# A change to a kernel

A Trainium2 kernel in Tile. Each change is traced through the code before it is run; then its result is given, and at the end why.

## The inputs

From the reference program:

~~~python
D_MODEL = 1024
BATCH = 1
SEQ = 256
DEPTH = 1
HEAD_DIM = 64
A_Q_HEADS = 8
A_KV_HEADS = 2
A_GROUP = A_Q_HEADS // A_KV_HEADS
B_HEADS = 4
B_V_DIM = 2 * HEAD_DIM
A_Q = A_Q_HEADS * HEAD_DIM
A_KV = A_KV_HEADS * HEAD_DIM
B_QK = B_HEADS * 2 * HEAD_DIM
B_V = B_HEADS * B_V_DIM
MIX_WIDTH = A_Q + B_V
IN_WIDTH = A_Q + 2 * A_KV + 2 * B_QK + B_V
D_FF = 4 * D_MODEL
GRID_W = 64
ROPE_THETA = 10000.0
REL_BUCKETS = 32
REL_MAX_DIST = 128
Q_BLOCK = 128
EPS = 1e-6
D_FF_2 = 2816
MLSTM_HEADS = 4
MLSTM_DQK = 128
MLSTM_DV = 256
MLSTM_CHUNK = 64
CONV_WIDTH = 4
FOX_HEADS = 16
FOX_DH = 64
FOX_BLOCK = 128
N_MOD = 9
MLSTM_QK = MLSTM_HEADS * MLSTM_DQK
MLSTM_V = MLSTM_HEADS * MLSTM_DV
FOX_W = FOX_HEADS * FOX_DH
MIX_SPLITS = (MLSTM_QK, MLSTM_QK, MLSTM_V, MLSTM_V, MLSTM_HEADS, MLSTM_HEADS, FOX_W, FOX_W, FOX_W, FOX_HEADS, D_MODEL, D_MODEL)
MIX_WIDTH_2 = 2 * MLSTM_QK + 2 * MLSTM_V + 2 * MLSTM_HEADS + 3 * FOX_W + FOX_HEADS + 2 * D_MODEL
def setup_inputs(seed=0):
    out = dict(first_inputs(seed))
    for name, value in second_inputs(seed + 1).items():
        if name != "x":
            out[name + "_2"] = value
    return out
def setup_inputs(seed=0):
    import zlib
    import numpy as np
    out = dict(_drawn_inputs(seed))
    spreads = {}
    factors = {'a_q_norm_g': 8.0,
     'a_k_norm_g': 8.0,
     'lambda_k1': 187.904,
     'lambda_q2': 7.536,
     'lambda_k2': 8.0,
     'b_ada_2': 6.011,
     'ffn1_norm_g_2': 8.0,
     'mix_norm_g_2': 8.0,
     'conv_w_2': 19.656,
     'conv_b_2': 200.0,
     'mlstm_norm_g_2': 55.491,
     'fox_q_norm_g_2': 8.0,
     'fox_k_norm_g_2': 8.0,
     'ffn2_norm_g_2': 8.0,
     'lambda_q1': 64.0}
    for name, (base, spread) in spreads.items():
        noise = np.random.default_rng([zlib.crc32(name.encode()), seed]).standard_normal(out[name].shape)
        drawn = base * np.exp(spread * noise) if base else spread * noise
        out[name] = __import__('jax').numpy.asarray(drawn.astype(out[name].dtype))
    for name, factor in factors.items():
        out[name] = (out[name] * factor).astype(out[name].dtype)
    return out
~~~

## The kernel

This version passes the check below. Parts that the changes do not touch are left out, as marked.

~~~python
import math
from collections import deque
from contextlib import ExitStack
import numpy as np
import concourse.bass as bass
import concourse.tile as tile
from concourse import bass_isa, mybir
from concourse._compat import with_exitstack
F32 = mybir.dt.float32
F32R = mybir.dt.float32r
BF16 = mybir.dt.bfloat16
AF = mybir.ActivationFunctionType
# ... lines 13 to 17 left out
P = 128
D = 1024
S = 256
FF2 = 2816
LAM0 = 0.8 - 0.6 * math.exp(0.0)
def constants():
# ... lines 24 to 32 left out
    onehot = np.zeros((32, 512), np.float32)
    onehot[bucket, np.arange(512)] = 1.0
    i = np.arange(P)
    ident = np.eye(P, dtype=np.float32)
# ... lines 37 to 42 left out
    packed = np.concatenate([mask_q, np.ascontiguousarray(mask_q.T), sel], axis=1)
    rope = np.concatenate([rope_c[:P], rope_c[P:], rope_s[:P], rope_s[P:]], axis=1)
    return {"ident": ident, "packed": np.ascontiguousarray(packed), "rope": np.ascontiguousarray(rope), "onehot": onehot}
def layout(a):
# ... lines 47 to 54 left out
    rows.append(np.concatenate([b, zero(b, P - N_GATE)], axis=-1))
    row = [a[n] for n in ("a_q_norm_g", "a_k_norm_g", "lambda_q1", "lambda_k1", "lambda_q2", "lambda_k2")]
    return {
        "rows": np.concatenate(rows, axis=0),
        "row": np.concatenate(row, axis=1),
        "gate_w": np.ascontiguousarray(apart(a["w_mix_2"])[0]),
# ... lines 61 to 63 left out
N_GATE = 68
C_MQ, C_MT, C_SEL, C_WIDTH = 0, 128, 256, 288
C_RC, C_RS = 0, 128
class Stream:
# ... lines 68 to 71 left out
        self.raw = {}
        self.out = {}
        self.n_load = self.n_split = 0
        self.live = 0
# ... lines 76 to 81 left out
            r = self.pool.tile([P, 2, 512], F32, tag="raw", name=f"raw{self.n_load}", bufs=self.RAW)
# ... lines 83 to 85 left out
    def split_to(self, i):
        nc = self.nc
        while self.n_split < min(i, len(self.items)):
            j = self.n_split
            w, k, c0, n, use, eng, room = self.items[j]
            if use is None and room is None and self.live == self.HL:
# ... lines 92 to 94 left out
            if use is not None:
                use(r, k, c0, n)
            else:
                if room is None:
                    hi = self.pool.tile([P, 2, 512], F32R, tag="hi", name=f"hi{j}", bufs=self.HL)
                    lo = self.pool.tile([P, 2, 512], F32R, tag="lo", name=f"lo{j}", bufs=self.HL)
                    self.live += 1
                else:
                    hi, lo = room()
                nc.scalar.activation(hi[:, :, :n], r[:, :, :n], AF.Copy)
                getattr(nc, eng).tensor_tensor(lo[:, :, :n], r[:, :, :n], hi[:, :, :n].bitcast(F32), ALU.subtract)
                self.out[j] = (hi, lo)
            self.n_split += 1
        self.load_to(self.n_split + self.RAW)
    def need(self, items):
        self.split_to(items[-1] + 1)
        assert self.n_split > items[-1]
    def done(self, items):
        for i in items:
            del self.out[i]
            if self.items[i][6] is None:
                self.live -= 1
@with_exitstack
def body(ctx: ExitStack, tc: tile.TileContext, a: dict, out: bass.AP):
    nc = tc.nc
    W = {k: v[0] for k, v in a.items() if k in _INS and k != "rel_bias"}
    const = ctx.enter_context(tc.tile_pool(name="const", bufs=1))
    wp = ctx.enter_context(tc.tile_pool(name="wp", bufs=1))
    big = ctx.enter_context(tc.tile_pool(name="big", bufs=10))
    modp = ctx.enter_context(tc.tile_pool(name="modp", bufs=4))
    scr = ctx.enter_context(tc.tile_pool(name="scr", bufs=3))
    sml = ctx.enter_context(tc.tile_pool(name="sml", bufs=4))
    dram = ctx.enter_context(tc.tile_pool(name="dram", bufs=1, space=bass.MemoryType.DRAM))
    phase = ExitStack()
    ph = phase.enter_context(tc.tile_pool(name="phase1", bufs=1))
    psum = ctx.enter_context(tc.tile_pool(name="psum", bufs=1, space=PSUM))
    count, in_phase1 = [0, 0], [True]
    def bank(tag, bufs, dt=F32):
        return psum.tile([P, 512], dt, tag=tag, name=tag, bufs=bufs)
    def acc():
        count[0] += 1
        return bank("flex", 1) if not in_phase1[0] and count[0] % 4 == 0 else bank("acc", 3)
    def aux(dt=F32):
        count[1] += 1
        return bank("flex", 1, dt) if in_phase1[0] and count[1] % 5 == 0 else bank("aux", 4, dt)
    def bigt(shape, dt=F32, name="big"):
        return big.tile(shape, dt, tag="big", name=name)
    def s512(name="s512", bufs=7):
        return scr.tile([P, 512], F32, tag="s512", name=name, bufs=bufs)
    def small(n, name="small"):
        return sml.tile([P, n], F32, tag=f"small{n}", name=name, bufs=6)
    def table(name):
        return tc.keep_in_program_order(nc.scalar.preload_act_table_set(name)).ins
    EXP, SILU, SIGM = "natural_log_exp_and_others", "silu_and_others", "sigmoid_and_others"
    table(EXP)
    x = const.tile([P, 2, D], F32, name="x")
    rows = s512("rows")[:, :P]
    nc.sync.dma_start(rows[:N_ROWS, :], a["rows"])
    ident = const.tile([P, P], F32, name="ident")
    nc.sync.dma_start(ident, a["ident"])
    ones = const.tile([P, P], F32, name="ones")
    nc.gpsimd.memset(ones, 1.0)
    psr = aux()
    for _ in range(7):
        nc.tensor.matmul(psr[:, :P], ones, ones, start=True, stop=True)
    for half in range(2):
        nc.sync.dma_start(x[:, 0, half * 512 : (half + 1) * 512], W["x"][0:P, half * 512 : (half + 1) * 512])
    def bcast(name):
        g = modp.tile([P, D], F32, tag="gB", name=name, bufs=1)
        nc.sync.dma_start(g, W[name].partition_broadcast(P))
        return g
    st = Stream(nc, wp)
    def chunk_items(w, k0, k1, c0, n, pool=(), rooms={}):
        return [st.add(w, k, c0, n, None, "gpsimd" if (k - k0) // 2 in pool else "vector", rooms.get(k)) for k in range(k0, k1, 2)]
    mha = const.tile([P, 16], F32, name="mha")
    nc.vector.memset(mha, -0.5)
    epsc = const.tile([P, 1], F32, name="epsc")
# ... lines 172 to 174 left out
    def rsqn(out_, in_, n, eps=None):
        nc.scalar.activation(out_, in_, AF.Ln, bias=epsc if eps is None else eps)
        nc.scalar.activation(out_, out_, AF.Exp, scale=-0.5)
        q = small(8, "newton")[:, :n]
        nc.vector.scalar_tensor_tensor(q, in_, EPS if eps is None else eps, out_, ALU.add, ALU.mult)
        nc.vector.scalar_tensor_tensor(q, q, -0.5, out_, ALU.mult, ALU.mult)
        nc.vector.scalar_tensor_tensor(out_, q, 1.5, out_, ALU.add, ALU.mult)
    def block(ps, xh, xl, k0, items, t, n, first, last, done=None, c0=0):
# ... lines 183 to 193 left out
        if done is None:
# ... lines 195 to 197 left out
    def operand(name, blocks=8):
        return [bigt([P, 4, 2, S], F32R, name) for _ in range(0, blocks, 4)]
# ... lines 200 to 243 left out
    def halves(dst, ps):
        for b in range(2):
            v = dst[:, b * S : (b + 1) * S]
            nc.scalar.activation(v, ps[b][:, S:], AF.Copy)
            nc.vector.tensor_tensor(v, v, ps[b][:, :S], ALU.add)
    def hl(src, X, k0):
        dh, dl = [X[k0 // 4][:, k0 % 4 : k0 % 4 + 2, i, :] for i in range(2)]
        v = src.rearrange("p (b q) -> p b q", b=2)
        nc.scalar.activation(dh, v, AF.Copy)
        nc.vector.tensor_tensor(dl, v, dh.bitcast(F32), ALU.subtract)
# ... lines 254 to 283 left out
    def fill(n=1):
        for _ in range(n):
            while filler:
                try:
                    next(filler[0])
                    break
                except StopIteration:
                    filler.popleft()
    def drain():
        while filler:
            fill()
    def to_hl(src, X, k0, t, nb=4, g=None):
        ps = aux()
        for b in range(nb):
            nc.tensor.transpose(ps[:, b * P : (b + 1) * P], src[:, b * P : (b + 1) * P], ident)
        v = ps[:, : nb * P].rearrange("p (b q) -> p b q", q=P)
        dh, dl = [X[k0 // 4][:, k0 % 4 : k0 % 4 + nb, i, t * P : (t + 1) * P] for i in range(2)]
        if g is None:
            nc.scalar.activation(dh, v, AF.Copy)
            nc.vector.tensor_tensor(dl, v, dh.bitcast(F32), ALU.subtract)
        else:
            nc.scalar.activation(dh, v, AF.Identity, bias=0.0, scale=g)
            nc.vector.scalar_tensor_tensor(dl, v, g, dh.bitcast(F32), ALU.mult, ALU.subtract)
    ssq = {}
    def sumsq(t, half):
        if half == 0:
            ssq[t] = small(2, "ssq")
        junk = s512("junk")
        nc.scalar.activation(junk, x[:, t, half * 512 : (half + 1) * 512], AF.Square, scale=1.0 / 32.0, accum_out=ssq[t][:, half : half + 1])
    def var_of(t):
        v = small(1, "var")
        nc.vector.tensor_scalar(v, ssq[t][:, 0:1], ssq[t][:, 1:2], EPS, ALU.add, ALU.add)
        return v
    def rstd_of(t):
        v = var_of(t)
        r = small(1, "rstd")
        rsq(r, v, 1)
        return r
    us = {}
    def xgain(t, half, g):
        us[t, half] = s512("u")
        c = slice(half * 512, (half + 1) * 512)
        nc.vector.tensor_tensor(us[t, half], x[:, t, c], g[:, c], ALU.mult)
    def xnorm(t, sh, X):
        r = rstd_of(t)
        for half in range(2):
            nc.vector.scalar_tensor_tensor(us[t, half], us[t, half], r, sh[:, half * 512 : (half + 1) * 512], ALU.mult, ALU.add)
        def pe():
            for half in range(2):
                to_hl(us[t, half], X, 4 * half, t)
        return pe
    def gained(t, half, g, X):
        ps = aux()
        for b in range(4):
            nc.tensor.transpose(ps[:, b * P : (b + 1) * P], x[:, t, (4 * half + b) * P : (4 * half + b + 1) * P], ident)
        dh, dl = [X[half][:, :, i, t * P : (t + 1) * P] for i in range(2)]
        for b in range(4):
# ... lines 341 to 358 stand in the diff
            r[:, :nh].unsqueeze(2).to_broadcast([P, nh, hd]),
            ALU.mult,
        )
    w_in = W["w_in"]
    mod = {}
    accs = {}
    def ada_items(m):
        def use(r, k, c0, n):
            o = c0 - m * D
            if k == 0 and o == 0:
                accs[m] = modp.tile([P, D], F32, tag="mod", name=f"macc{m}")
                nc.gpsimd.memset(accs[m], 0.0)
                nc.sync.dma_start(accs[m][0:1, :], W["b_ada_2"][m * D : (m + 1) * D].unsqueeze(0))
            for j in range(2):
                v = accs[m][:, o : o + n]
                p = s512("p")[:, :n]
                nc.scalar.activation(p, r[:, j, :n], AF.Identity, bias=0.0, scale=sc[:, k + j : k + j + 1])
                nc.gpsimd.tensor_tensor(v, v, p, ALU.add)
            if k == 6 and o + n == D:
                mod[m] = modp.tile([P, D], F32, tag="mod", name=f"mod{m}")
                nc.gpsimd.partition_all_reduce(mod[m], accs[m], P, bass_isa.ReduceOp.add)
                if m % 3 == 1:
                    g = bcast(("ffn1_norm_g_2", "mix_norm_g_2", "ffn2_norm_g_2")[m // 3])
                    nc.vector.scalar_tensor_tensor(mod[m], mod[m], 1.0, g, ALU.add, ALU.mult)
        return [(W["w_ada_2"], k, m * D + o, 512, use) for k in range(0, 8, 2) for o in (0, 512)]
    def add_ada(lst, n):
        for _ in range(n):
            if lst:
                st.add(*lst.pop(0))
    def spread(lst, w):
        t, n = sum(w), len(lst)
        at = iter([n * sum(w[: i + 1]) // t for i in range(len(w))])
# ... lines 391 to 397 stand in the diff
    def room_big():
        r = bigt([P, 2, 2, 512], F32R, "wbig")
        return r[:, 0], r[:, 1]
    def room_ph():
        r = ph.tile([P, 2, 2, 512], F32R, name="wph")
        return r[:, 0], r[:, 1]
    it_wo = []
    for kh, rooms in ((0, [room_big, room_big, room_ph]), (4, [])):
        it_wo.append([])
        for n in range(2):
            own = {k: rooms.pop(0) for k in (kh, kh + 2) if rooms}
            it_wo[-1].append(chunk_items(W["w_out"], kh, kh + 4, n * 512, 512, (), own))
        add_ada(ada, 1)
    def down_items(w, groups, last, nxt, n_rooms):
        its = []
        for k0, k1 in groups:
            its.append((k0, []))
            for n in range(2):
                its[-1][1].append(chunk_items(w, k0, k1, n * 512, 512))
                nxt()
        free = [room_big] * n_rooms
        fin = []
        for n in range(2):
            fin.append(chunk_items(w, *last, n * 512, 512, (), {k: free.pop() for k in range(*last, 2) if free}))
        return its, (last[0], fin)
    def ffn_items(w_i, w_o, nxt):
        its = []
# ... lines 425 to 432 left out
    it_up = []
    nxt = spread(ada, (0, 0, 0, 2, 2, 2, 2, 2, 2, 2, 2, 2, 0, 0))
    for c in range(8):
        it_up.append(chunk_items(W["w_up"], 0, 8, c * 512, 512))
        nxt()
    it_dn = down_items(W["w_down"], ((0, 8), (8, 16), (16, 26)), (26, 32), nxt, 6)
    it_f1i, it_f1o = ffn_items(W["ffn1_w_in_2"], W["ffn1_w_out_2"], spread(ada_items(3) + ada_items(4), (0, 0, 1, 1, 1, 1, 1, 1, 1, 1, 1, 1, 3, 3, 0, 0)))
    nxt = spread(ada_items(5) + ada_items(6) + ada_items(7), (0, 0, 1, 1, 1, 2, 1, 2, 1, 2, 1, 2, 1, 2, 1, 2, 4))
    it_mix = {}
    for nm, c0, cs in (
        ("vm", 1024, 2), ("qm", 0, 1), ("km", 512, 1), ("qf", 3080, 2), ("kf", 4104, 2), ("vf", 5128, 2),
        ("om", 2048, 2), ("gb", 7192, 2), ("ga", 6168, 2),
    ):
        it_mix[nm] = []
        for c in range(cs):
            it_mix[nm].append(chunk_items(W["w_mix_2"], 0, 8, c0 + c * 512, 512, (1, 3)))
            nxt()
    it_bb, it_ba = [], []
    for its, w in ((it_bb, "w_branch_b_2"), (it_ba, "w_branch_a_2")):
        for n in range(2):
            its.append(chunk_items(W[w], 0, 8, n * 512, 512))
            if w[-3] == "b" and n == 1:
                nxt()
    it_wo2, free = [], [room_big] * 2
    for n in range(2):
# ... lines 458 to 463 stand in the diff
    X = operand("X")
    xv = views(X)
    nc.tensor.transpose(psr[:, :N_ROWS], rows[:N_ROWS, :], ident[:N_ROWS, :N_ROWS])
    cols = const.tile([P, N_ROWS], F32, name="cols")
    nc.vector.tensor_copy(cols, psr[:, :N_ROWS])
    for t in range(2):
        for half in range(2):
            gained(t, half, R_GA, X)
        st.split_to(2 * t + 2)
    r1, e1 = const.tile([P, 2], F32, name="r1"), const.tile([P, 2], F32, name="e1")
    for t in range(2):
        for half in range(2):
            sumsq(t, half)
# ... lines 477 to 482 stand in the diff
    gbq, fqg, gbk = gq8[:, 0:1], gq8[:, 1:9], cols[:, R_BK : R_BK + 1]
    gsub = const.tile([P, 1], F32, name="gsub")
    nc.vector.tensor_scalar(gsub, cols[:, R_SUB : R_SUB + 1], 1.0 - LAM0, None, ALU.mult)
    def col(r, i):
        return cols[:, r + i : r + i + 1]
    row = s512("row")[:, :N_ROW]
    nc.sync.dma_start(row, a["row"][0].partition_broadcast(P))
    rope_t = s512("rope_t")[:, :256]
    nc.sync.dma_start(rope_t, a["rope"])
    gq = row[:, O_AQ:O_LAM].rearrange("p (w d) -> p w d", w=2)
    rc = ph.tile([P, 2, 2, 64], F32, name="rc")
    rs = ph.tile([P, 2, 2, 64], F32, name="rs")
# ... lines 495 to 501 stand in the diff
            for dst, o, g in ((rc, C_RC, gq), (rs, C_RS, gsw)):
                nc.vector.scalar_tensor_tensor(
                    dst[:, t, w, :], rope_t[:, o + t * 64 : o + (t + 1) * 64], f, g[:, w, :], ALU.mult, ALU.mult
                )
    nlam = const.tile([P, 1], F32, name="nlam")
    lt = ph.tile([P, 2, 64], F32, name="lt")
    ls = const.tile([P, 2], F32, name="ls")
    lv = row[:, O_LAM:N_ROW].rearrange("p (a b d) -> p a b d", a=2, b=2)
    nc.vector.tensor_tensor(lt, lv[:, :, 0, :], lv[:, :, 1, :], ALU.mult)
    nc.vector.tensor_reduce(ls, lt, AX, ALU.add)
    nc.scalar.activation(ls, ls, AF.Exp)
    nc.vector.tensor_scalar(nlam, ls[:, 1:2], ls[:, 0:1], LAM0, ALU.subtract, ALU.subtract)
    va = ph.tile([P, 2, P], F32, name="va")
    kaT = ph.tile([P, S], F32, name="kaT")
    def rope(nrm, t, w, nh, dst):
        n = nh * 64
        m1, m2 = s512("m1"), s512("m2")
        c = rc[:, t, w, :].unsqueeze(1).to_broadcast([P, nh, 64])
        nc.vector.tensor_tensor(m1[:, :n].rearrange("p (h d) -> p h d", d=64), nrm, c, ALU.mult)
        nv = nrm.rearrange("p h (a b c) -> p h a b c", a=2, b=2)
        mv = m2[:, :n].rearrange("p (h a b c) -> p h a b c", a=2, b=2, c=16)
        sv = rs[:, t, w, :].rearrange("p (a b c) -> p a b c", a=2, b=2)
        for b in range(2):
            s_ = sv[:, :, b, :].unsqueeze(1).to_broadcast([P, nh, 2, 16])
            nc.vector.tensor_tensor(mv[:, :, :, b, :], nv[:, :, :, 1 - b, :], s_, ALU.mult)
        g = dst.shape[1]
        nc.vector.tensor_tensor(
            dst, m1[:, :n].rearrange("p (g j d) -> p g j d", g=g, d=64), m2[:, :n].rearrange("p (g j d) -> p g j d", g=g, d=64), ALU.add
        )
    def ev_kava(t, ps):
        nc.scalar.activation(va[:, t, :], ps[:, 128:256], AF.Identity, bias=0.0, scale=r1[:, t : t + 1])
        kn, kr = s512("kn"), s512("kr")
        head_norm(ps[:, :128], 2, 64, kn[:, :128], eps=e1[:, t : t + 1])
        rope(kn[:, :128].rearrange("p (h d) -> p h d", d=64), t, 1, 2, kr[:, :128].rearrange("p (g j d) -> p g j d", g=1, d=64))
        def pe():
            p2 = aux()
            nc.tensor.transpose(p2[:, :P], kr[:, :P], ident)
# ... lines 539 to 551 stand in the diff
                nc.tensor.transpose(p2[:, b * P : (b + 1) * P], qr[:, b * P : (b + 1) * P], ident)
            nc.scalar.activation(qaT[:, :, t * P : (t + 1) * P], p2.rearrange("p (b q) -> p b q", q=P), AF.Copy)
        later.append(pe)
    kbT = bigt([P, 4, S], F32, "kbT")
    qbT = bigt([P, 4, S], F32, "qbT")
    vb = bigt([P, 2, 512], F32, "vb")
    def ev_b(dst, g):
        def f(t, ps):
            kn = s512("kn")
            head_norm(ps, 8, 64, kn, eps=e1[:, t : t + 1])
            def pe():
                p2 = acc()
                for b in range(4):
                    nc.tensor.transpose(p2[:, b * P : (b + 1) * P], kn[:, b * P : (b + 1) * P], ident)
                nc.scalar.activation(
                    dst[:, :, t * P : (t + 1) * P], p2.rearrange("p (b q) -> p b q", q=P), AF.Identity, bias=0.0, scale=g
                )
            later.append(pe)
        return f
    def ev_vb(t, ps):
        nc.scalar.activation(vb[:, t, :], ps, AF.Identity, bias=0.0, scale=r1[:, t : t + 1])
    MX = operand("MX")
    mv = views(MX)
    def pipelined(units, stages):
        n, m = len(units), len(stages)
        for i in range(n + m - 1):
            for s in range(m):
                u = i - s
                if 0 <= u < n:
                    stages[s](units[u])
            fill()
    def gqa():
        pv, rec, ex, exT = {}, {}, {}, {}
        def scores(u):
            qt, jp, g = u
            if jp == g == 0:
                rec[qt] = small(8, "rec")
            ps = aux()
            for i in range(2):
                nc.tensor.matmul(
                    ps[:, i * S : (i + 1) * S], qaT[g * 64 : (g + 1) * 64, 2 * jp + i, qt * P : (qt + 1) * P],
                    kaT[g * 64 : (g + 1) * 64, :], start=True, stop=True,
# ... lines 594 to 603 stand in the diff
            e = ex.pop(u)
            p2 = aux()
            for b in range(4):
                nc.tensor.transpose(p2[:, b * P : (b + 1) * P], e[:, b * P : (b + 1) * P], ident)
            eT = s512("eT")
            nc.scalar.activation(eT, p2, AF.Copy)
            exT[u] = eT
        def pvs(u):
            qt, jp, g = u
            if jp == g == 0:
                pv[qt] = acc()
            eT = exT.pop(u)
            for i in range(2):
                h = 4 * g + 2 * jp + i
                for kt in range(2):
                    nc.tensor.matmul(
                        pv[qt][:, h * 64 : (h + 1) * 64], eT[:, (2 * i + kt) * P : (2 * i + kt + 1) * P], va[:, kt, g * 64 : (g + 1) * 64],
                        start=kt == 0, stop=kt == 1,
                    )
            if jp == g == 1:
                oa = s512("oa")
                nc.vector.tensor_tensor(
                    oa.rearrange("p (h d) -> p h d", d=64), pv[qt].rearrange("p (h d) -> p h d", d=64),
                    rec[qt].unsqueeze(2).to_broadcast([P, 8, 64]), ALU.mult,
                )
                fill()
                to_hl(oa, MX, 0, qt)
        return scores, trans, pvs
    def diff():
        pv, at, atT, rec = {}, {}, {}, {}
        def scores(u):
            qt, hp = u
            if hp == 0:
                rec[qt] = small(8, "recb")
            s = []
            nm, sm, rr = small(4, "nm"), small(4, "sm"), small(4, "rr")
            for c in range(2):
                ps = aux()
                for i in range(2):
                    h = 2 * hp + i
                    nc.tensor.matmul(
                        ps[:, i * S : (i + 1) * S], qbT[c * 64 : (c + 1) * 64, h, qt * P : (qt + 1) * P],
                        kbT[c * 64 : (c + 1) * 64, h, :], start=True, stop=True,
                    )
                s.append(s512("s"))
                nc.vector.tensor_tensor(
                    s[c].rearrange("p (h k) -> p h k", h=2), ps.rearrange("p (h k) -> p h k", h=2),
                    bias[:, 2 * hp : 2 * hp + 2, qt, :], ALU.add,
                )
                nc.vector.tensor_reduce(nm[:, 2 * c : 2 * c + 2], s[c].rearrange("p (h k) -> p h k", h=2), AX, ALU.max, negate=True)
                for i in range(2):
                    z = 2 * c + i
                    nc.scalar.activation(
                        s[c][:, i * S : (i + 1) * S], s[c][:, i * S : (i + 1) * S], AF.Exp, bias=nm[:, z : z + 1], accum_out=sm[:, z : z + 1]
                    )
            nc.vector.reciprocal(rr[:, 2:4], sm[:, 2:4])
            nc.vector.scalar_tensor_tensor(rr[:, 0:2], rr[:, 2:4], nlam, sm[:, 0:2], ALU.mult, ALU.mult)
            for i in range(2):
                v = slice(i * S, (i + 1) * S)
                nc.vector.scalar_tensor_tensor(s[0][:, v], s[1][:, v], rr[:, i : i + 1], s[0][:, v], ALU.mult, ALU.add)
            nc.vector.scalar_tensor_tensor(rec[qt][:, 2 * hp : 2 * hp + 2], sm[:, 0:2], EPS, sm[:, 0:2], ALU.mult, ALU.mult)
            at[u] = s[0]
        def trans(u):
            att = at.pop(u)
            p2 = aux()
            for b in range(4):
                nc.tensor.transpose(p2[:, b * P : (b + 1) * P], att[:, b * P : (b + 1) * P], ident)
            aT = s512("aT")
            nc.scalar.activation(aT, p2, AF.Copy)
            atT[u] = aT
        def pvs(u):
            qt, hp = u
            if hp == 0:
                pv[qt] = bank("flex", 1)
            aT = atT.pop(u)
            for i in range(2):
                h = 2 * hp + i
                for kt in range(2):
                    nc.tensor.matmul(
                        pv[qt][:, h * P : (h + 1) * P], aT[:, (2 * i + kt) * P : (2 * i + kt + 1) * P], vb[:, kt, h * P : (h + 1) * P],
                        start=kt == 0, stop=kt == 1,
                    )
            if hp == 1:
                ob = s512("ob")
                head_norm(pv[qt], 4, P, ob, each=rec[qt])
                fill()
                to_hl(ob, MX, 4, qt, g=gsub)
# ... lines 691 to 731 stand in the diff
    nc.vector.tensor_scalar(sc, sc, 1.0, None, ALU.add)
    nc.vector.reciprocal(sc, sc)
    nc.vector.tensor_tensor(sc, sc, c8, ALU.mult)
    ready = set()
    def named(nm, xv):
        yield from chunk(xv, it_c[nm], 512, evs[nm])
        ready.add(nm)
    for nm in ("kb", "qb", "vb"):
        filler.append(named(nm, xv))
    def have(*nms):
        if not ready.issuperset(nms):
            while not ready.issuperset(nms):
                fill()
            flush()
    wo_ps = {}
    def wout_q(t, kh):
        for n in range(2):
            if kh == 0:
                wo_ps[n, t] = acc()
            st.need(it_wo[kh][n])
            block(wo_ps[n, t], *mv, 4 * kh, it_wo[kh][n], t, 512, kh == 0, kh == 1)
            if kh == 1:
                ev_wo(n, t, wo_ps[n, t])
            yield
    r2 = const.tile([P, 2], F32, name="r2")
    def ev_res(n, t, ps):
        c = slice(n * 512, (n + 1) * 512)
        nc.vector.tensor_tensor(x[:, t, c], ps, x[:, t, c], ALU.add)
        sumsq(t, n)
    X = operand("X")
    def ev_wo(n, t, ps):
        ev_res(n, t, ps)
        gained(t, n, R_GM, X)
        if n == 1:
            nc.vector.reciprocal(r2[:, t : t + 1], var_of(t))
    gqa_stages, gqa_units = gqa(), [(qt, jp, g) for qt in range(2) for jp in range(2) for g in range(2)]
    diff_stages, diff_units = diff(), [(qt, hp) for qt in range(2) for hp in range(2)]
    units = [(gqa_stages, u, (), 0) for u in gqa_units] + [(diff_stages, u, ("kb", "qb"), 1) for u in diff_units]
    def step(i, stages, u, needs, kh):
        if i == 0:
            have(*needs)
        if i == 2 and kh == 1:
            have("vb")
# ... lines 775 to 781 stand in the diff
            if 0 <= i - j < len(units):
                step(j, *units[i - j])
        fill()
    drain()
    flush()
    phase.close()
    in_phase1[0] = False
    xv = views(X)
    U = operand("U", 32)
    Xu = X
    def ev_up(c):
        def f(t, ps):
            r = s512("r")
            nc.scalar.activation(r, ps, AF.Relu)
            nc.scalar.activation(r, r, AF.Square)
            later.append(lambda: to_hl(r, U, 4 * c, t))
        return f
    def ev_upx(c):
        def f(h, ps):
            r = s512("r")
            halves(r, ps)
            if c < 7:
                nc.scalar.activation(r, r, AF.Relu)
                nc.vector.tensor_tensor(r, r, r, ALU.mult)
            else:
                nc.vector.scalar_tensor_tensor(r, r, 0.0, r, ALU.max, ALU.mult)
# ... lines 808 to 813 stand in the diff
        pss = {}
        for g, (k0, items) in enumerate(its):
            for n in range(2):
                st.need(items[n])
                for t in range(2):
                    if g == 0:
                        pss[n, t] = acc()
                    block(pss[n, t], *uv, k0, items[n], t, 512, g == 0, fine and n == t == 1 and g == len(its) - 1)
                    if g == n == 0:
                        flush()
                    if t == 0:
                        st.split_to(items[n][-1] + 5)
        k0, items = last
        st.need(items[0] + items[1])
        for t in range(2):
            for n in range(2):
                if fine and n == t == 1:
                    evac(n, t, pss[n, t], store=False)
                    for c0 in (0, S):
                        ps = aux()
                        block(ps, *uv, k0, items[n], t, c0 + S, True, True, c0 == S, c0)
                        evac(n, t, ps, c0, c0 + S)
                    continue
                if n == t == 1:
                    norm(0)
                block(pss[n, t], *uv, k0, items[n], t, 512, False, True)
# ... lines 840 to 851 left out
    def ev_gated(m, f, last):
        def ev(n, t, ps, c0=0, c1=512, store=True):
            c = slice(n * 512 + c0, n * 512 + c1)
            d = s512("d")[:, c0:c1]
# ... lines 856 to 870 left out
    def ffn_(its_in, its_out, xv, m, last):
# ... lines 872 to 874 left out
        def ev_a(n):
            def f(t, ps):
                s_[t] = s512("silu")
# ... lines 878 to 885 left out
        def ev_ax(h, ps):
            s_[h] = s512("silu")
            halves(s_[h], ps)
            nc.scalar.activation(s_[h], s_[h], AF.Silu)
        def ev_bx(c):
            def f(h, ps):
                u = s512("u")
# ... lines 893 to 908 left out
    ph = ctx.enter_context(tc.tile_pool(name="phase2", bufs=1))
    g_ml = ph.tile([P, D], F32, name="g_ml")
    nc.sync.dma_start(g_ml, W["mlstm_norm_g_2"].rearrange("h d -> (h d)").partition_broadcast(P))
    ones_s = ph.tile([N_GATE, S], F32, name="ones_s")
# ... lines 913 to 915 left out
    def biased(c0, n=512):
        b = ph.tile([P, 512], F32, tag="bb", name="bb", bufs=2)
        nc.sync.dma_start(b[:, :n], b_mix[c0 : c0 + n].partition_broadcast(P))
        return b
    vm = bigt([P, 2, 4, 257], F32, "vm")
# ... lines 921 to 929 left out
    gps = aux()[:N_GATE]
    for k in range(8):
        x2 = X[k // 4][:, k % 4]
        def both():
            nc.tensor.matmul(gps, gateh[:, k], x2.rearrange("p a q -> p (a q)"), start=k == 0, stop=k == 7)
        if k < 7:
            both()
        nc.tensor.matmul(gps[:, :S], gatel[:, k], x2[:, 0, :], start=False, stop=False)
        if k == 7:
            both()
    gt, gl, gf, gm = [s512(n)[:N_GATE] for n in ("gt", "gl", "gf", "gm")]
    nc.scalar.activation(gt[:, :S], gps[:, S:], AF.Identity, bias=cols[:N_GATE, R_GB : R_GB + 1], scale=1.0)
# ... lines 942 to 944 left out
    tc.keep_in_program_order(nc.scalar.activation(gl[:, :S], gl[:, :S], AF.Exp))
    tc.keep_in_program_order(nc.scalar.activation(gl[:, :S], gl[:, :S], AF.Ln, bias=ones[:N_GATE, 0:1]))
    silu_set = table(SILU)
    nc.vector.scalar_tensor_tensor(gl[:, :S], gt[:, :S], 0.0, gl[:, :S], ALU.min, ALU.subtract)
    FA = ph.tile([P, 2, 2, 4], F32, name="FA")
    eM = FA[:, :, 1, :]
    FMP = ph.tile([96, 2, 384], BF16, name="FMP")
# ... lines 952 to 956 left out
    nc.vector.tensor_tensor(gf[i4, :S], gt[i4, :S], gm[i4, S:], ALU.subtract)
# ... lines 958 to 960 left out
    def gates_pe():
        ps = aux()
        for t in range(2):
            nc.tensor.transpose(ps[:, t * 96 : t * 96 + N_GATE], gf[:, t * P : (t + 1) * P], ident[:N_GATE, :N_GATE])
        v = ps[:, :192].rearrange("p (t g c) -> p t g c", t=2, g=3)
        nc.vector.tensor_copy(FA, v[:, :, 1:3, 0:4])
    def gate_parts():
        v = lambda w: w[0:16, :].rearrange("p (a q) -> p a q", a=2)
        src = v(gf)
        res = v(s512("r16"))
        b = ph.tile([16, 2, S], BF16, name="b16")
        nc.vector.tensor_copy(FMP[0:16, :, :S], src)
        nc.vector.tensor_tensor(res, src, FMP[0:16, :, :S], ALU.subtract)
        nc.vector.tensor_copy(b, res)
        nc.vector.tensor_copy(FMP[32:48, :, :S], b)
        nc.vector.tensor_tensor(res, res, b, ALU.subtract)
# ... lines 977 to 980 left out
    qkm = bigt([P, 8, S], F32, "qkm")
    def conv(blk, ps):
        z, y = s512("z"), s512("y")
        nc.gpsimd.memset(z[:, 0:3], 0.0)
        nc.scalar.activation(z[:, 3:259], ps[:, :S], AF.Identity, bias=col(R_MIX, blk), scale=1.0)
# ... lines 986 to 1014 left out
    nc.scalar.activation(eM, eM, AF.Exp, scale=-1.0)
    def ev_plain(dst, c, c0):
        b = biased(c0 + c * 512)
        def f(t, ps):
            nc.vector.tensor_tensor(dst[:, t, c * 512 : (c + 1) * 512], ps, b, ALU.add)
        return f
    qfT, kfT, vf = bigt([P, 8, S], F32, "qfT"), bigt([P, 8, S], F32, "kfT"), bigt([P, 2, D], F32, "vf")
    def ev_f(dst, c, c0, gain):
        b = biased(c0 + c * 512)
        def f(t, ps):
            z = s512("z")
            nc.vector.tensor_tensor(z, ps, b, ALU.add)
            head_norm(z, 8, 64, z)
            def pe():
                p2 = aux()
                for i in range(4):
                    nc.tensor.transpose(p2[:, i * P : (i + 1) * P], z[:, i * P : (i + 1) * P], ident)
                nc.vector.tensor_tensor(
                    dst[:, 4 * c : 4 * c + 4, t * P : (t + 1) * P], p2.rearrange("p (b q) -> p b q", q=P),
                    gain[:, 4 * c : 4 * c + 4].unsqueeze(2).to_broadcast([P, 4, P]), ALU.mult,
# ... lines 1035 to 1043 left out
    hA = bigt([P, 2, 4, S], F32, "hA")
    den = ph.tile([P, 2, 4], F32, name="den")
    hms = ph.tile([P, 2, 4], F32, name="hms")
    def mlstm():
        sd, sts = {}, {}
        def scores(h):
            pk, pd = aux(), aux()
# ... lines 1051 to 1053 left out
            sn = selb[:, 16 + h : 17 + h].to_broadcast([96, P])
            nc.tensor.matmul(pd[:, 0:384], sn, AP, start=True, stop=False)
            nc.tensor.matmul(pd[:, 0:P], identb, maskt, start=False, stop=False)
            nc.tensor.matmul(pd[:, S:384], identb, maskt, start=False, stop=True)
            dt = s512("dt")
            nc.scalar.activation(dt[:, 0:S], pd[:, 0:S], AF.Exp, bias=FA[:, 0, 0, h : h + 1])
            nc.scalar.activation(dt[:, S : S + P], pd[:, S : S + P], AF.Exp, bias=FA[:, 1, 0, h : h + 1])
            nc.vector.scalar_tensor_tensor(dt[:, : S + P], pk[:, : S + P], P ** -0.5, dt[:, : S + P], ALU.mult, ALU.mult)
            sts[h] = dt
        def nums(h):
            dt = sts.pop(h)
            for t in range(2):
                ps = aux()
# ... lines 1067 to 1072 left out
                junk = s512("junk")
                nc.scalar.activation(junk[:, :S], ps[:, :S], AF.Square, scale=1.0 / 16.0, accum_out=hms[:, t, h : h + 1])
# ... lines 1075 to 1077 left out
    fill()
    mlstm()
    co = ph.tile([P, 2, 4], F32, name="co")
    ct = ph.tile([P, 2, 4], F32, name="ct")
# ... lines 1082 to 1086 left out
    cr = ph.tile([P, 2, 4], F32, name="cr")
# ... lines 1088 to 1091 left out
    om = bigt([P, 2, D], F32, "om")
    gb = bigt([P, 2, D], F32, "gb")
    ga = bigt([P, 2, D], F32, "ga")
# ... lines 1095 to 1097 left out
    yb = bigt([P, 2, D], F32, "yb")
    def fox():
        ex, exT, pv, rec = {}, {}, {}, {}
        def scores(h):
            b, g = divmod(h, 2)
            hs = slice(g * 64, (g + 1) * 64)
            if h % 4 == 0:
                rec[h // 4] = small(8, "rec")
            ps = aux()
            sp = selb[:, h : h + 1]
            sn = selb[:, 16 + h : 17 + h].to_broadcast([96, P])
            nc.tensor.matmul(ps[:, 0:384], sn, FP, start=True, stop=False)
            nc.tensor.matmul(ps[:, 0:S], FP[:, P:S], sp.to_broadcast([96, S]), start=False, stop=False)
            nc.tensor.matmul(ps[:, S:384], FP[:, 0:P], sp.to_broadcast([96, P]), start=False, stop=False)
            nc.tensor.matmul(ps[:, P:384], identb, maskq, start=False, stop=False)
            nc.tensor.matmul(ps[:, 0:S], qfT[hs, b, P:S], kfT[hs, b, :], start=False, stop=False)
            nc.tensor.matmul(ps[:, S:384], qfT[hs, b, 0:P], kfT[hs, b, 0:P], start=False, stop=True)
            nm, sm = small(2, "nm"), small(2, "sm")
            e = s512("e")
            for t, v in ((0, slice(S, 384)), (1, slice(0, S))):
                nc.vector.tensor_reduce(nm[:, t : t + 1], ps[:, v], AX, ALU.max, negate=True)
                nc.scalar.activation(e[:, v], ps[:, v], AF.Exp, bias=nm[:, t : t + 1], accum_out=sm[:, t : t + 1])
            nc.vector.reciprocal(rec[h // 4].rearrange("p (t h) -> p t h", t=2)[:, :, h % 4], sm)
            ex[h] = e
        def trans(h):
            e = ex.pop(h)
            p2 = aux()
            for i in range(3):
                nc.tensor.transpose(p2[:, i * P : (i + 1) * P], e[:, i * P : (i + 1) * P], ident)
            eT = s512("eT")
            nc.vector.tensor_copy(eT[:, :384], p2[:, :384])
            exT[h] = eT
        def pvs(h):
            if h % 4 == 0:
                pv[h // 4] = aux()
# ... lines 1133 to 1138 left out
            if h % 4 == 3:
                u = h // 4
                for t in range(2):
                    nc.vector.tensor_tensor(
                        yb[:, t, u * S : (u + 1) * S].rearrange("p (h d) -> p h d", d=64), o[:, t, :, :],
                        rec[u][:, 4 * t : 4 * t + 4].unsqueeze(2).to_broadcast([P, 4, 64]), ALU.mult,
# ... lines 1145 to 1148 left out
    for t in range(2):
        for half in range(2):
            to_hl(yb[:, t, half * 512 : (half + 1) * 512], ybX, 4 * half, t)
            fill()
# ... lines 1153 to 1165 left out
    mg = bigt([P, 2, D], F32, "mg")
# ... lines 1167 to 1185 left out
    def ev_ba(c):
        v = slice(c * 512, (c + 1) * 512)
        def f(t, ps):
            d = s512("d")
# ... lines 1190 to 1211 left out
_INS = [
    "x", "attn_norm_g", "w_in", "a_q_norm_g", "a_k_norm_g", "b_q_norm_g", "b_k_norm_g", "lambda_q1", "lambda_k1",
    "lambda_q2", "lambda_k2", "b_subln_g", "rel_bias", "w_out", "mlp_norm_g", "w_up", "w_down", "c_2", "w_ada_2",
# ... lines 1215 to 1233 left out
~~~

## The check

Each version is built for the chip and then run in the instruction-level simulator with its race detector on. The run must end, and the outputs must be finite and agree with the reference within bounds. A version can fail by a data race, a semaphore race, a deadlock, NaN or inf, wrong values, a read of memory that it has not written, or a refusal by the build. The simulator fills memory that was never written with NaN and refuses most reads of bytes that still belong to an earlier tile. Tile gives a tile its slot at its first write; tiles of one tag take their slots in the order in which the code first writes them, while other ready work may be reordered; a deadlock over slots is found when the kernel is built. The race detector takes semaphore waits and drains, with what follows from them, as order. Queue order serves between TensorE's matmuls and transposes, except in the row-tile case below; on another engine it does not order a compute instruction's write after an earlier compute instruction's read, whatever the distance. It also counts as data races, when nothing orders them, two engines on one PSUM bank and 32-partition quadrant, reads included; two matmuls from different row tiles of one tiling mode into one bank and quadrant; and two Pool instructions in which different Q7 cores both read or both write the same 16 partitions, the cores being counted from each operand's start partition. A wait on an engine's compute instruction covers its earlier compute instructions. Most reads of SBUF or PSUM bytes last written under another tensor's name are refused, padding included.

## Change 1, to the kernel above

~~~diff
--- before.py
+++ after.py
@@ -341,18 +341,21 @@
             v, gain = ps[:, b * P : (b + 1) * P], cols[:, g + 4 * half + b : g + 4 * half + b + 1]
             nc.scalar.activation(dh[:, b], v, AF.Identity, bias=0.0, scale=gain)
             nc.vector.scalar_tensor_tensor(dl[:, b], v, gain, dh[:, b].bitcast(F32), ALU.mult, ALU.subtract)
-    def head_norm(src, nh, hd, dst, eps=None, each=None):
+    def head_norm(src, nh, hd, dst, eps=None, each=None, r=None):
         n = nh * hd
         sq = s512("sq")
         nc.scalar.activation(sq[:, :n], src, AF.Square, scale=1.0 / math.sqrt(hd))
         m = small(8, "ms")
         nc.vector.tensor_reduce(m[:, :nh], sq[:, :n].rearrange("p (h d) -> p h d", d=hd), AX, ALU.add)
-        r = small(8, "rs")
+        if r is None:
+            r = small(8, "rs")
         if each is not None:
             nc.vector.tensor_tensor(m[:, :nh], m[:, :nh], each[:, :nh], ALU.add)
             rsq(r[:, :nh], m[:, :nh], nh)
         else:
             rsqn(r[:, :nh], m[:, :nh], nh, eps)
+        if dst is None:
+            return
         nc.vector.tensor_tensor(
             dst.rearrange("p (h d) -> p h d", d=hd),
             src.rearrange("p (h d) -> p h d", d=hd),
@@ -391,7 +394,7 @@
         return lambda: add_ada(lst, next(at) - (n - len(lst)))
     ada = ada_items(0) + ada_items(1) + ada_items(2)
     cdef = {
-        "kava": (512, 256, (1,)), "qa": (0, 512, (0, 1)), "kb": (1280, 512, ()), "qb": (768, 512, (0, 1, 2, 3)),
+        "kava": (512, 256, ()), "qa": (0, 512, ()), "kb": (1280, 512, ()), "qb": (768, 512, (0, 1, 2, 3)),
         "vb": (1792, 512, (1, 2, 3)),
     }
     it_c = {nm: chunk_items(w_in, 0, 8, *v) for nm, v in cdef.items()}
@@ -458,6 +461,10 @@
         it_wo2.append(chunk_items(W["w_out_2"], 0, 8, n * 512, 512, (), {k: free.pop() for k in range(0, 8, 2) if free}))
     it_f2i, it_f2o = ffn_items(W["ffn2_w_in_2"], W["ffn2_w_out_2"], spread(ada_items(8), (0, 0, 1, 1, 1, 1, 1, 1, 1, 1, 0, 0, 0, 0, 0, 0)))
     st.load_to(2)
+    rb = const.tile([32, 4], F32, name="rb")
+    nc.sync.dma_start(rb, a["rel_bias"])
+    oh = s512("oh")[:32]
+    nc.sync.dma_start(oh, a["onehot"])
     nc.sync.dma_start(x[:, 1, :], W["x"][P:S, :])
     st.load_to(4)
     norms = {}
@@ -477,6 +484,19 @@
         v = var_of(t)
         rsq(r1[:, t : t + 1], v, 1)
         nc.vector.tensor_scalar(e1[:, t : t + 1], v, EPS, None, ALU.mult)
+    bias = bigt([P, 4, 2, S], F32, "bias")
+    for h in range(4):
+        psb = aux()
+        nc.tensor.matmul(psb, rb[:, h : h + 1].to_broadcast([32, P]), oh, start=True, stop=True)
+        v = bias[:, h].rearrange("p t k -> p (t k)")
+        if h % 2:
+            nc.vector.tensor_copy(v, psb)
+        else:
+            nc.scalar.activation(v, psb, AF.Copy)
+    pitch = 512
+    toep = dram.tile([4, P * (pitch + 1)], F32, name="toep")
+    nc.sync.dma_start(toep.rearrange("h (p j) -> p h j", j=pitch + 1)[:, :, :512], bias.rearrange("p h t k -> p h (t k)"))
+    tr = toep[:, : P * pitch].rearrange("h (p j) -> p h j", j=pitch)
     gq8 = const.tile([P, 9], F32, name="gq8")
     nc.vector.tensor_scalar(gq8[:, 0:1], cols[:, R_BQ : R_BQ + 1], 0.125, None, ALU.mult)
     nc.vector.tensor_scalar(gq8[:, 1:9], cols[:, R_FQ : R_FQ + 8], 0.125, None, ALU.mult)
@@ -495,7 +515,7 @@
     gsw = ph.tile([P, 2, 64], F32, name="gsw")
     gv, gw = gq.rearrange("p w (a b c) -> p w a b c", a=2, b=2), gsw.rearrange("p w (a b c) -> p w a b c", a=2, b=2)
     for b in range(2):
-        nc.gpsimd.tensor_copy(gw[:, :, :, b, :], gv[:, :, :, 1 - b, :])
+        nc.vector.tensor_copy(gw[:, :, :, b, :], gv[:, :, :, 1 - b, :])
     for t in range(2):
         for w in range(2):
             f = 0.125 if w == 0 else 1.0
@@ -539,13 +559,14 @@
             nc.scalar.activation(kaT[:, t * P : (t + 1) * P], p2[:, :P], AF.Copy)
         later.append(pe)
     qaT = bigt([P, 4, S], F32, "qaT")
+    rq = ph.tile([P, 2, 8], F32, name="rq")
     def ev_qa(t, ps):
-        qn, qr = s512("qn"), s512("qr")
-        head_norm(ps, 8, 64, qn, eps=e1[:, t : t + 1])
+        qr = s512("qr")
         rope(
-            qn.rearrange("p (h d) -> p h d", d=64), t, 0, 8,
+            ps.rearrange("p (h d) -> p h d", d=64), t, 0, 8,
             qr.rearrange("p (j g d) -> p g j d", g=2, d=64),
         )
+        head_norm(ps, 8, 64, None, eps=e1[:, t : t + 1], r=rq[:, t, :])
         def pe():
             p2 = aux()
             for b in range(4):
@@ -594,10 +615,14 @@
                 )
             nm, sm = small(2, "nm"), small(2, "sm")
             nc.vector.tensor_reduce(nm, ps.rearrange("p (g k) -> p g k", g=2), AX, ALU.max, negate=True)
+            h = 4 * g + 2 * jp
+            nc.vector.tensor_tensor(nm, nm, rq[:, qt, h : h + 2], ALU.mult)
             e = s512("e")
             for i in range(2):
-                nc.scalar.activation(e[:, i * S : (i + 1) * S], ps[:, i * S : (i + 1) * S], AF.Exp, bias=nm[:, i : i + 1], accum_out=sm[:, i : i + 1])
-            h = 4 * g + 2 * jp
+                nc.scalar.activation(
+                    e[:, i * S : (i + 1) * S], ps[:, i * S : (i + 1) * S], AF.Exp, bias=nm[:, i : i + 1],
+                    scale=rq[:, qt, h + i : h + i + 1], accum_out=sm[:, i : i + 1],
+                )
             nc.vector.reciprocal(rec[qt][:, h : h + 2], sm)
             ex[u] = e
         def trans(u):
@@ -691,41 +716,9 @@
         return scores, trans, pvs
     evs = {"kb": ev_b(kbT, gbk), "qb": ev_b(qbT, gbq), "vb": ev_vb}
     opening(xv, it_c["kava"], 256, ev_kava, it_c["qa"], 512, ev_qa)
-    rb = const.tile([32, 4], F32, name="rb")
-    nc.sync.dma_start(rb, a["rel_bias"])
-    psb = aux()
-    bias = bigt([P, 4, 2, S], F32, "bias")
-    oh = bias[:32, 0].rearrange("p t k -> p (t k)")
-    trow = bias[:4, 1].rearrange("p t k -> p (t k)")
-    nc.sync.dma_start(oh, a["onehot"])
-    nc.tensor.matmul(psb[:4, :512], rb, oh, start=True, stop=True)
-    nc.vector.tensor_copy(trow, psb[:4, :512])
-    pitch = 512
-    toep = dram.tile([4, P * (pitch + 1)], F32, name="toep")
-    tw = toep.rearrange("h (p j) -> h p j", j=pitch + 1)
-    nc.sync.dma_start(tw[:, :, :512], trow.unsqueeze(1).to_broadcast([4, P, 512]))
-    tr = toep[:, : P * pitch].rearrange("h (p j) -> p h j", j=pitch)
     for qt in range(2):
         o = 255 - P * qt
         nc.sync.dma_start(bias[:, :, qt, :], tr[:, :, o : o + S])
-    packed = s512("packed")[:, :C_WIDTH]
-    nc.sync.dma_start(packed, a["packed"])
-    gateh = const.tile([P, 8, N_GATE], F32R, name="gateh")
-    gatel = const.tile([P, 8, N_GATE], F32R, name="gatel")
-    for k in (0, 4):
-        gater = s512("gater")[:, : 4 * N_GATE].rearrange("p (k c) -> p k c", k=4)
-        nc.sync.dma_start(gater, a["gate_w"][k * P : (k + 4) * P].rearrange("(k p) c -> p k c", p=P))
-        nc.scalar.activation(gateh[:, k : k + 4], gater, AF.Copy)
-        nc.vector.tensor_tensor(gatel[:, k : k + 4], gater, gateh[:, k : k + 4].bitcast(F32), ALU.subtract)
-    identb = const.tile([P, P], BF16, name="identb")
-    maskq = const.tile([P, 2 * P], BF16, name="maskq")
-    maskt = const.tile([P, P], BF16, name="maskt")
-    selb = const.tile([96, 32], BF16, name="selb")
-    nc.gpsimd.tensor_copy(identb, ident)
-    for i in range(2):
-        nc.gpsimd.tensor_copy(maskq[:, i * P : (i + 1) * P], packed[:, C_MQ : C_MQ + P])
-    nc.gpsimd.tensor_copy(maskt, packed[:, C_MT : C_MT + P])
-    nc.gpsimd.tensor_copy(selb, packed[:96, C_SEL : C_SEL + 32])
     sc = const.tile([P, 8], F32, name="sc")
     c8 = cols[:, R_C : R_C + 8]
     nc.scalar.activation(sc, c8, AF.Exp, scale=-1.0)
@@ -775,7 +768,7 @@
         stages[i](u)
         if i == 2 and all(u[1:]):
             filler.append(wout_q(u[0], kh))
-    fill()
+    fill(2)
     flush()
     for i in range(len(units) + 2):
         for j in range(3):
@@ -808,6 +801,24 @@
             hl(r, U, 4 * c + 2 * h)
         return f
     opening(xv, it_up[0], 512, ev_up(0), it_up[1], 512, ev_up(1))
+    packed = s512("packed")[:, :C_WIDTH]
+    nc.sync.dma_start(packed, a["packed"])
+    gateh = const.tile([P, 8, N_GATE], F32R, name="gateh")
+    gatel = const.tile([P, 8, N_GATE], F32R, name="gatel")
+    for k in (0, 4):
+        gater = s512("gater")[:, : 4 * N_GATE].rearrange("p (k c) -> p k c", k=4)
+        nc.sync.dma_start(gater, a["gate_w"][k * P : (k + 4) * P].rearrange("(k p) c -> p k c", p=P))
+        nc.scalar.activation(gateh[:, k : k + 4], gater, AF.Copy)
+        nc.vector.tensor_tensor(gatel[:, k : k + 4], gater, gateh[:, k : k + 4].bitcast(F32), ALU.subtract)
+    identb = const.tile([P, P], BF16, name="identb")
+    maskq = const.tile([P, 2 * P], BF16, name="maskq")
+    maskt = const.tile([P, P], BF16, name="maskt")
+    selb = const.tile([96, 32], BF16, name="selb")
+    nc.scalar.activation(identb, ident, AF.Copy)
+    for i in range(2):
+        nc.scalar.activation(maskq[:, i * P : (i + 1) * P], packed[:, C_MQ : C_MQ + P], AF.Copy)
+    nc.scalar.activation(maskt, packed[:, C_MT : C_MT + P], AF.Copy)
+    nc.scalar.activation(selb, packed[:96, C_SEL : C_SEL + 32], AF.Copy)
     for c in range(2, 8):
         run(across(Xu, it_up[c], 512, ev_upx(c)))
     def down(its, last, uv, evac, fine=False):
~~~

### Trace

1. Hunks in order.
- `head_norm`: optional `r`, early return when `dst is None`; tags `small8`, `s512`.
- `cdef`: `kava` and `qa` lo-splits go from GpSimd to VectorE.
- `rb` [32,4] and `oh` (now an `s512` tile, 32 partitions) are loaded near the start.
- `bias` (tag `big`) is written early: four matmuls into `aux()` banks, ScalarE/VectorE copies, one DMA into DRAM `toep`.
- `gsw` copy moves to VectorE.
- `ev_qa`: `rope` reads PSUM `ps` directly; new `rq` [P,2,8] in `ph`; `qn` is gone.
- `gqa.scores`: `nm *= rq`, Exp gets `scale=rq`.
- Old bias block removed; the reload `bias[:, :, qt, :] <- tr` stays; `packed`, gate and mask setup removed here.
- `fill()` becomes `fill(2)`.
- `packed`, `gateh`, `gatel`, `identb`, `maskq`, `maskt`, `selb` set up after the `it_up` opening, copies on ScalarE.

2. `head_norm` with `dst=None`. Is `rq` written before it is read? `rsqn(r[:, :nh], ...)` writes `rq[:, t, :8]` for t = 0, 1 inside `opening(... ev_qa)`. The first read outside `rsqn` is in `scores`, run from the `units` loop later in the code. `ph` is still phase1 there, since `phase.close()` follows `drain()` and `flush()`. Written first, under one name.

3. Algebra of the moved normalisation. Old: q = rope(ps·r). `rope` is linear within a head and r is one scalar per token and head, so rope(ps·r) = r·rope(ps). The gain and 0.125 sit in `rc`, `rs`, untouched. New exponent: `scale*ps + bias` = r·s − r·max(s), since `nm` holds −max (`negate=True`) times r. r > 0, so the exponent stays ≤ 0 up to rounding and Exp cannot overflow.

4. Head index. `dst` is `qr.rearrange("p (j g d) -> p g j d", g=2)` and `m1` is viewed as `(g j d)`, so source head = 4g + j lands at block j, columns g·64. After the transposes `qaT[g*64:(g+1)*64, j]` holds head 4g + j, with j = `2*jp + i`. Unit (0,0,0): h = 0, 1. Unit (0,1,0): h = 2, 3. Unit (1,1,1): h = 6, 7, slice `rq[:, 1, 6:8]`, in range. Partition of `ps` is the query token of tile `qt`, matching `rq[:, qt]`. `h` is now defined before the `tensor_tensor` and still serves `rec[qt][:, h:h+2]`. The indices agree.

5. `rope` on PSUM. `tensor_tensor(m1, nrm, c)` and `tensor_tensor(mv, nv, s_)` each have one PSUM input and one SBUF input. The Trainium skill, "PSUM — Partial Sum Buffer", allows a VectorE instruction at most one tensor input from PSUM; met. ScalarE's Square in `head_norm` reads the same bank. Do the two reads collide? Tile serialises two engines on one bank of a tile, and no `tile_critical` surrounds these lines. `ps` is released after the Square, its last accessor.

6. Bias matmul. Stationary `rb[:, h:h+1].to_broadcast([32, P])`, K = 32, M = 128; moving `oh` [32,512]; output 512 fp32, one bank, `start=True, stop=True`. Both operands start at partition 0, fp32 in SBUF. `psb[p, n]` = rb[bucket(n), h] on every partition, the same row that `trow[h]` held. Banks: `psr` is count 1, four `gained` calls take 2 to 5 (5 is `flex`), `psb` takes 6 to 9, all tag `aux`, four slots. K = 32 is a row tile at row 0 only, and each `psb` is its own tile, so no two row tiles share a bank. Each bank has one reader engine: ScalarE for h = 0, 2, VectorE for h = 1, 3.

7. Toeplitz addresses. Write: element h·65664 + p·513 + j, j < 512, source `bias` [P,4,512] with the partition in dim 0. Rows of 512 at pitch 513 do not overlap; column 512 is never written. Read: p·512 + o + k = p·513 + (o + k − p). qt = 0, o = 255: offset runs from 128 (p = 127, k = 0) to 510 (p = 0, k = 255). qt = 1, o = 127: from 0 to 382. Every offset lies in 0..511, so only written bytes are read. The reload overwrites `bias` after the store has read it; both are tracked accesses on pool tiles, so Tile places completion waits store → reload.

8. Tag `s512`, 7 slots, with `oh` live from the start. Early tiles: `rows` (last read at the `psr` transpose), `oh`, four `junk` in `sumsq`: six. `oh` is released by the four matmuls, which precede `row` and `rope_t` in the code and need only `rb` and `aux` slots freed by `psr` and `gained`. `ev_qa` takes `qr`, `m1`, `m2`, `sq`, one fewer than before. No cycle forms here.

9. Tag `big`, 10 slots. `bias` is now first written before `qaT`, `kbT`, `qbT`, `vb`, `MX`; formerly after the opening. Phase-1 tiles: X (2), `bias`, `qaT`, `kbT`, `qbT`, `vb`, MX (2) = 9, plus two `wbig` and the second X (2), which depend on releases. The early start covers only the period with X, `bias`, `qaT` live, four slots. From the end of the opening on, the live set equals the old one.

10. `flex` rotation. `count[1]` shifts by +3 for later `aux()` calls (four added, one removed after the opening). `aux` lands on `flex` at every fifth call, and `diff.pvs` holds `bank("flex", 1)` from hp = 0 to hp = 1. Can an `aux` on `flex` sit inside that window and block? Units 8 to 11 are diff. `pvs(0,0)` runs at i = 10, `pvs(0,1)` at i = 11; between them `scores(1,1)` takes two `aux`, `trans(1,0)` one. A `flex` tile there would wait for the release of `pv[0]`, whose remaining matmuls need `aT` of unit (0,1), made at i = 10 before the window; the scheduler may run them first. For `pv[1]`: opened at i = 12 after `trans(1,1)`, closed at i = 13. In `pvs`, `to_hl` takes `aux` after `head_norm` has read `pv`. A filler step between may take `aux` too; `chunk`, `opening` and `flush` are left out, so the count at that point cannot be formed. The printed dependencies give no cycle.

11. `fill(2)`. One more step of `named("kb")` before `flush()`. It writes `kbT` through `later`; `have("kb","qb")` still guards the reads. `chunk` is left out.

12. Moved setup. First printed readers outside this setup: `gateh`, `gatel` in the `gps` loop, `selb`, `identb`, `maskt` in `mlstm`, `maskq` in `fox`, all in phase 2, after the new place. ScalarE Copy fp32 → bf16 into SBUF is legal; `packed[:96, 256:288]` is inside `C_WIDTH` = 288. `gater` 4·68 = 272 columns fits. Three short-lived `s512` tiles join at most four `r` tiles pending in `later`: seven, and the three release without TensorE. The removed block held no manual waits.

13. `cdef` and `gsw`. fp32 subtract and copy in SBUF on VectorE, inputs at partition 0; the `lo` write is the form the default `"vector"` branch issues.

14. Weighing. No certain fault appears. The possible ones are a slot cycle through the shifted `flex` count, then the fp32 broadcast stationary operand at build. The riskiest new access is `rope` reading `ps` beside ScalarE's Square, closed by Tile's same-bank ordering; `rsqn` into `rq[:, t, :]` closes the new reads. The version is expected to pass.

Verdict before the run: it passes the check (chance of passing: 80 in 100).

### Result

The version deadlocked.

~~~text
DeadlockException: Deadlock detected!
Tile mix_norm_g_2_4527 (needed by I-4528, InstDMACopy from kernel.py::164) is waiting for a slot of tag 'gB' of pool 'modp' (bufs=1); all of that tag's slots are held by ffn1_norm_g_2_2452.
Tile raw33_1415 (needed by I-1416, InstDMACopy from kernel.py::83) is waiting for a slot of tag 'raw' of pool 'wp' (bufs=4); all of that tag's slots are held by raw24_873, raw29_1228, raw31_1281, raw32_1287.
Tile hi31_1423 (needed by I-1425, InstActivation from kernel.py::104) is waiting for a slot of tag 'hi' of pool 'wp' (bufs=6); all of that tag's slots are held by hi23_885, hi25_1224, hi26_1230, hi27_1277, hi28_1283, hi30_1417.
Tile flex_1152 (needed by I-1153, InstMatmult from kernel.py::669) is waiting for a slot of tag 'flex' (without tag= or offset=, a tile's tag is its name) of pool 'psum' (bufs=1); all of that tag's slots are held by flex_1131.
Tile acc_1193 (needed by I-1194, InstMatmult from kernel.py::191) is waiting for a slot of tag 'acc' (without tag= or offset=, a tile's tag is its name) of pool 'psum' (bufs=3); all of that tag's slots are held by acc_1066, acc_1086, acc_1136.
If the tiles on a line above must be live at the same time, raise bufs= for their tag or give some of them another tag.
  line 1241, in kernel: with tile.TileContext(nc, schedule_with_timeline_sim=True) as tc:
~~~

## Trying a fix

The third waiter, `flex_1152`, is needed by line 669, the matmul of `diff.scores`. Its holder `flex_1131` is likely `pv[0]`, taken in `pvs(0,0)` at i = 10. At i = 11 `scores(1,1)` calls `aux()` before `pvs(0,1)` finishes `pv[0]`. Step 10 saw this window but missed the `s512` order: tile `s` of `scores(1,1)` is first written after the blocked matmul, while `ob` and `sq`, which release `pv[0]`, come later in that tag. That closes a cycle. The four early `psb = aux()` calls in place of one later call move `count[1]` by 3 and likely set it off. The acc, hi, raw and gB lines likely follow. Requests in the window must avoid `flex`; `diff.trans` has the same slip through `aT`. Naming the bank there holds for any count.

~~~diff
--- before.py
+++ after.py
@@ -664,5 +664,5 @@
             nm, sm, rr = small(4, "nm"), small(4, "sm"), small(4, "rr")
             for c in range(2):
-                ps = aux()
+                ps = bank("aux", 4)
                 for i in range(2):
                     h = 2 * hp + i
@@ -691,5 +691,5 @@
         def trans(u):
             att = at.pop(u)
-            p2 = aux()
+            p2 = bank("aux", 4)
             for b in range(4):
                 nc.tensor.transpose(p2[:, b * P : (b + 1) * P], att[:, b * P : (b + 1) * P], ident)
~~~

`scores` and `trans` of `diff` now never ask for `flex`, so `s` and `aT` get written and `ob` and `sq` can follow and free `pv[0]`. PSUM stays at eight banks. The count no longer advances at twelve calls, so a later call, such as a `gained` or `to_hl`, may land on `flex`; neither of these two first writes an `s512` tile behind its bank. A fault hidden behind the build, in the early bias table or the moved setup, remains possible. Chance of passing: 82 in 100.

The patched version passed the check.

The run confirms that the build now ends and that the change as patched agrees with the reference in the simulator; it was not run on a chip. The patch cures the fault. In the message `flex_1152` is the fourth waiter, not the third. The patch gives up the fifth bank for the twelve `aux()` calls in `diff`. The edit of `trans` was not tested alone. A `gained` tile from a filler step may still take `flex` beside `pv`, but no cycle shows in the printed lines.

## Why change 1 failed

The rule that decides is the check's: tiles of one tag are first written in code order. What protected the lines before was only the phase of a counter. Taking the left-out helpers to make no `aux()` call, the window between `pvs(0,0)` and `pvs(0,1)` held calls 37 to 39 in the passing kernel, none a multiple of 5. Three more calls make them 40 to 42, and 40 takes `flex`.

On a chip. The build stops while the instructions are being ordered, so no program exists and nothing reaches a chip.

The trace in hindsight. Step 10 reached the window and closed it wrongly: a `flex` tile "would wait for the release of `pv[0]`, whose remaining matmuls need `aT` of unit (0,1)". For that release it weighed only the matmuls, not the later read by `head_norm(pv[qt], 4, P, ob, each=rec[qt])`. So "The printed dependencies give no cycle" is false. The step also dropped the count as one that "cannot be formed", though the printed calls alone give a number to test against the shift of 3 that it had found.

Step 14's "No certain fault appears" falls with it. Its second suspicion, the fp32 broadcast stationary operand, stands in the patched version, which builds.

To carry over. When a change adds or removes calls to a counter-driven bank chooser that sometimes returns a one-slot tag, recount which call lands on that tag while a long-lived tile holds it. Follow the holder to its last reader and check whether any tile that its remaining uses need, their output tiles included, queues by tag order behind a tile fed from the waiting bank.
